# Copying overlapping windows of a batched sequence into a dense output

A Trainium2 kernel in Tile, and a series of changes to it. Each change is traced through the code, then its result is given.

Each output window is two neighbouring 32-row blocks of `x`, so the kernel consists of DMA copies only. The scalar queue stages 11 of the 32 batches through six SBUF tiles: it loads 128 blocks into a tile and stores them twice, as first and second halves, ordered by the semaphores `loaded` and `stored`. Every staged batch but the last stores all 128 rows each time, so one row spills into window 0 of the next batch and one into window 126 of the batch before. The sync queue copies the other 21 batches from DRAM to DRAM: 112 windows of each at once, and the other 15, where one of them holds a spilled row, only after `wait_stored`. The direct copies and the last staged stores are counted on `done`, which the sync queue awaits at its full total.

## The reference

~~~python
import numpy as np
def setup_inputs():
    batch, length, dim = (32, 4096, 256)
    window_size = 64
    stride = 32
    return {'x': np.random.randn(batch, length, dim).astype(np.float32), 'window_size': window_size, 'stride': stride}
def reference(x: np.ndarray, window_size: int, stride: int) -> np.ndarray:
    batch, length, dim = x.shape
    n_windows = (length - window_size) // stride + 1
    result = np.zeros((batch, n_windows, window_size, dim), dtype=np.float32)
    for i in range(n_windows):
        start = i * stride
        result[:, i] = x[:, start:start + window_size].copy()
    return result
import numpy as _np_drawn
_drawn = setup_inputs
def setup_inputs():
    _np_drawn.random.seed(210685406)
    return _drawn()
~~~

## The kernel

This version passes the check below.

~~~python
from contextlib import ExitStack
import concourse.bass as bass
import concourse.tile as tile
from concourse import mybir
from concourse._compat import with_exitstack
DIRECT, IN, OUT = 32768, 16384, 16384
class Copier:
    def __init__(self, nc, tc, x, out, B, L, D, W, S, n_win):
        assert W == 2 * S and L % S == 0
        self.nc, self.tc, self.x, self.out = nc, tc, x, out
        self.B = B
        self.blk = S * D
        self.nb = L // S
        self.nw = n_win
        self.total = 0
        self.done = tc.alloc_semaphore("done")
    def xap(self, block, dims):
        return bass.AP(self.x.tensor, self.x.offset + block * self.blk, dims)
    def oap(self, elem, dims):
        return bass.AP(self.out.tensor, self.out.offset + elem, dims)
    def count(self, dma):
        dma.then_inc(self.done, 16)
        self.total += 16
    def windows(self, q, b, w0, n, half=None):
        blk = self.blk
        size = 2 * blk if half is None else blk
        off = blk if half else 0
        self.count(
            q.dma_start(
                out=self.oap((b * self.nw + w0) * 2 * blk + off, [[2 * blk, n], [1, size]]),
                in_=bass.AP(
                    self.x.tensor,
                    self.x.offset + (b * self.nb + w0) * blk + off,
                    [[blk, n], [1, size]],
                ),
                max_dma_last_dim=DIRECT,
            )
        )
    def load(self, q, t, b):
        return q.dma_start(
            out=t[:, :], in_=self.xap(b * self.nb, [[self.blk, self.nb], [1, self.blk]]),
            max_dma_last_dim=IN,
        )
    def store(self, q, t, b, half, p0=0, n=None):
        blk = self.blk
        n = self.nb if n is None else n
        w = b * self.nw + p0 - half
        return q.dma_start(
            out=self.oap(w * 2 * blk + half * blk, [[2 * blk, n], [1, blk]]),
            in_=t[p0 : p0 + n, :],
            max_dma_last_dim=OUT,
        )
class Staging:
    def __init__(self, c, pool, dtype, batches, bufs):
        self.c, self.batches = c, batches
        self.tiles = [pool.tile([128, c.blk], dtype, name=f"xb{i}") for i in range(bufs)]
        self.loaded = [c.tc.alloc_semaphore(f"loaded{i}") for i in range(bufs)]
        self.stored = [c.tc.alloc_semaphore(f"stored{i}") for i in range(bufs)]
    def load(self, q, g):
        n, i = divmod(g, len(self.tiles))
        if n:
            q.wait_ge(self.stored[i], 32 * n)
        self.c.load(q, self.tiles[i], self.batches[g]).then_inc(self.loaded[i], 16)
    def store(self, q, g):
        n, i = divmod(g, len(self.tiles))
        q.wait_ge(self.loaded[i], 16 * (n + 1))
        if g == len(self.batches) - 1:
            for half, p0, rows in ((0, 0, 112), (0, 112, 15), (1, 1, 15), (1, 16, 112)):
                self.c.count(self.c.store(q, self.tiles[i], self.batches[g], half, p0, rows))
            return
        for half in (0, 1):
            self.c.store(q, self.tiles[i], self.batches[g], half).then_inc(self.stored[i], 16)
    def wait_stored(self, q, g):
        n, i = divmod(g, len(self.tiles))
        q.wait_ge(self.stored[i], 32 * (n + 1))
    def run(self, q):
        bufs = len(self.tiles)
        for first in range(0, len(self.batches), bufs):
            group = range(first, min(first + bufs, len(self.batches)))
            for g in group:
                self.load(q, g)
            for g in group:
                self.store(q, g)
@with_exitstack
def kernel_body(
    ctx: ExitStack,
    tc: tile.TileContext,
    x: bass.AP,
    window_size: bass.AP,
    stride: bass.AP,
    out: bass.AP,
):
    nc = tc.nc
    W, S = int(window_size), int(stride)
    B, L, D = x.shape
    n_win = (L - W) // S + 1
    assert out.shape == (B, n_win, W, D)
    c = Copier(nc, tc, x, out, B, L, D, W, S, n_win)
    staged = [*range(1, B - 3, 3), B - 2]
    direct = [b for b in range(B) if b not in staged]
    pool = ctx.enter_context(tc.tile_pool(name="xb", bufs=1))
    st = Staging(c, pool, x.dtype, staged, 6)
    ring_d, ring_s = nc.sync, nc.scalar
    spilled = staged[:-1]
    def rest(b):
        for n in (b - 1, b + 1):
            if n in spilled:
                st.wait_stored(ring_d, spilled.index(n))
        c.windows(ring_d, b, 0 if b - 1 in spilled else 112, 15)
    with tc.tile_critical():
        st.run(ring_s)
        free = [b for b in direct if b - 1 not in spilled and b + 1 not in spilled]
        direct = free + [b for b in direct if b not in free]
        late = 8
        for i, b in enumerate(direct):
            w0 = 15 if b - 1 in spilled else 0
            for j in range(7):
                if j % 3 == 1 or (j == 3 and i % 5 != 2):
                    c.windows(ring_d, b, w0 + 16 * j, 16, 0)
                    c.windows(ring_d, b, w0 + 16 * j, 16, 1)
                else:
                    c.windows(ring_d, b, w0 + 16 * j, 16)
            if b in free:
                rest(b)
            elif i >= len(free) + late:
                rest(direct[i - late])
        for b in direct[-late:]:
            rest(b)
        ring_d.wait_ge(c.done, c.total)
_INS = ['x', 'window_size', 'stride']
_OUTS = [((32, 127, 64, 256), 'float32')]
_NUMBERS = {'window_size': 64, 'stride': 32}
def kernel(**inputs):
    import numpy as _np
    import concourse.bacc as _bacc
    import concourse.tile as _tile
    from concourse import mybir as _mybir
    from concourse.bass_utils import run_bass_kernel_spmd as _run
    nc = _bacc.Bacc("TRN2", target_bir_lowering=False, num_devices=1)
    arrays, args = {}, []
    for name in _INS:
        if name in _NUMBERS:
            args.append(_NUMBERS[name])
            continue
        a = _np.ascontiguousarray(inputs[name])
        if a.dtype.kind in "iu":
            a = a.astype(_np.int64)
        arrays[f"in_{name}_dram"] = a
        args.append(nc.dram_tensor(f"in_{name}_dram", a.shape, _mybir.dt.from_np(a.dtype), kind="ExternalInput").ap())
    for i, (shape, dtype) in enumerate(_OUTS):
        dt = _mybir.dt.from_np(_np.dtype(dtype))
        args.append(nc.dram_tensor(f"out_{i}_dram", shape, dt, kind="ExternalOutput").ap())
    with _tile.TileContext(nc) as tc:
        kernel_body(tc, *args)
    r = _run(nc, [arrays], core_ids=[0])
    got = tuple(r.results[0][f"out_{i}_dram"] for i in range(len(_OUTS)))
    return got[0]
~~~

## The check

Each version is built for the chip and then run in the instruction-level simulator with its race detector on. The run must end, and the outputs must be finite and agree with the reference within bounds. A version can fail by a data race (a PSUM bank conflict among them), a semaphore race, a deadlock, NaN or inf, wrong values, a read of memory that it has not written, or a refusal by the build. The simulator fills memory that was never written with NaN and refuses most reads of bytes that still belong to an earlier tile. Tile gives a tile its slot at its first write; tiles of one tag take their slots in the order in which the code first writes them, while other ready work may be reordered; a deadlock over slots is found when the kernel is built.

## Change 1, to the kernel above

This one passes the check and is taken as given; some later changes start from it.

~~~diff
--- before.py
+++ after.py
@@ -4,6 +4,7 @@
 from concourse import mybir
 from concourse._compat import with_exitstack
 DIRECT, IN, OUT = 32768, 16384, 16384
+PIECES = (32768, 16384,)
 class Copier:
     def __init__(self, nc, tc, x, out, B, L, D, W, S, n_win):
         assert W == 2 * S and L % S == 0
@@ -21,11 +22,14 @@
     def count(self, dma):
         dma.then_inc(self.done, 16)
         self.total += 16
-    def windows(self, q, b, w0, n, half=None):
+    def count_last(self, dma):
+        dma.then_inc(self.last, 16)
+        self.last_total += 16
+    def windows(self, q, b, w0, n, half=None, piece=DIRECT, count=None):
         blk = self.blk
         size = 2 * blk if half is None else blk
         off = blk if half else 0
-        self.count(
+        (count or self.count)(
             q.dma_start(
                 out=self.oap((b * self.nw + w0) * 2 * blk + off, [[2 * blk, n], [1, size]]),
                 in_=bass.AP(
~~~

## Change 2, on top of change 1

~~~diff
--- before.py
+++ after.py
@@ -4,7 +4,6 @@
 from concourse import mybir
 from concourse._compat import with_exitstack
 DIRECT, IN, OUT = 32768, 16384, 16384
-PIECES = (32768, 16384,)
 class Copier:
     def __init__(self, nc, tc, x, out, B, L, D, W, S, n_win):
         assert W == 2 * S and L % S == 0
@@ -22,9 +21,6 @@
     def count(self, dma):
         dma.then_inc(self.done, 16)
         self.total += 16
-    def count_last(self, dma):
-        dma.then_inc(self.last, 16)
-        self.last_total += 16
     def windows(self, q, b, w0, n, half=None, piece=DIRECT, count=None):
         blk = self.blk
         size = 2 * blk if half is None else blk
@@ -37,7 +33,7 @@
                     self.x.offset + (b * self.nb + w0) * blk + off,
                     [[blk, n], [1, size]],
                 ),
-                max_dma_last_dim=DIRECT,
+                max_dma_last_dim=piece,
             )
         )
     def load(self, q, t, b):
@@ -106,30 +102,48 @@
     st = Staging(c, pool, x.dtype, staged, 6)
     ring_d, ring_s = nc.sync, nc.scalar
     spilled = staged[:-1]
-    def rest(b):
-        for n in (b - 1, b + 1):
-            if n in spilled:
-                st.wait_stored(ring_d, spilled.index(n))
-        c.windows(ring_d, b, 0 if b - 1 in spilled else 112, 15)
+    waits = {b: [g for g, n in enumerate(spilled) if abs(n - b) == 1] for b in direct}
+    per, loads, stores = 6, 6 * 17, 34
+    def first(b):
+        return 0 if b - 1 not in spilled else 8 if len(waits[b]) == 2 else 15
+    def rest_parts(b):
+        if len(waits[b]) == 2:
+            return [(0, 8), (120, 7)]
+        return [(0 if b - 1 in spilled else 112, 15)]
+    def stored_turn(b):
+        return max(
+            [(g // per) * (loads + per * stores) + loads + (g % per + 1) * stores for g in waits[b]],
+            default=0,
+        )
     with tc.tile_critical():
         st.run(ring_s)
-        free = [b for b in direct if b - 1 not in spilled and b + 1 not in spilled]
-        direct = free + [b for b in direct if b not in free]
-        late = 8
-        for i, b in enumerate(direct):
-            w0 = 15 if b - 1 in spilled else 0
+        turns = share = 0
+        rests = []
+        def rest(slack):
+            nonlocal turns
+            for b in list(rests):
+                if turns >= stored_turn(b) + slack:
+                    rests.remove(b)
+                    for g in waits[b]:
+                        st.wait_stored(ring_d, g)
+                    for w, n in rest_parts(b):
+                        c.windows(ring_d, b, w, n)
+                        turns += 3
+        for b in direct:
             for j in range(7):
-                if j % 3 == 1 or (j == 3 and i % 5 != 2):
-                    c.windows(ring_d, b, w0 + 16 * j, 16, 0)
-                    c.windows(ring_d, b, w0 + 16 * j, 16, 1)
+                at = turns % (loads + per * stores)
+                share += 12 if at < loads else 9
+                if share >= 12:
+                    share -= 12
+                    turns += 4
+                    c.windows(ring_d, b, first(b) + 16 * j, 16, 0)
+                    c.windows(ring_d, b, first(b) + 16 * j, 16, 1)
                 else:
-                    c.windows(ring_d, b, w0 + 16 * j, 16)
-            if b in free:
-                rest(b)
-            elif i >= len(free) + late:
-                rest(direct[i - late])
-        for b in direct[-late:]:
-            rest(b)
+                    turns += 3
+                    c.windows(ring_d, b, first(b) + 16 * j, 16)
+            rests.append(b)
+            rest(34)
+        rest(-10000)
         ring_d.wait_ge(c.done, c.total)
 _INS = ['x', 'window_size', 'stride']
 _OUTS = [((32, 127, 64, 256), 'float32')]
~~~

The change drops `PIECES` and `count_last`, passes `piece` to the DMA, and holds remainder windows in a `rests` list that `rest(slack)` issues by an estimated turn count. Two things are to be checked: whether `first` and `rest_parts` together cover all 127 windows of each direct batch, and whether every remainder is issued, after its neighbours' `stored` waits, by the end of `rest(-10000)`.

`staged` is 1, 4, ..., 28 and 30, and `spilled` leaves out 30, so each of the 21 direct batches has at most one index in `waits`. Where `b - 1` is spilled, `first` gives 15: seven passes of 16 windows write windows 15 to 126, and `rest_parts` adds (0, 15). Otherwise they write 0 to 111 and the remainder is (112, 15). Both make 127, and a spilled row, at window 0 or window 126, always lies in the remainder.

`rests.append(b)` takes every direct batch, and `rest` removes one only as it issues it. The largest `stored_turn` belongs to g = 9: 306 + 102 + 136 = 544. With a slack of -10000 every batch still listed meets the test. Ahead of each remainder that holds a spilled row, `st.wait_stored(ring_d, g)` asks for 32 or 64 on `stored[i]`. A tile's second batch is loaded only after its first 32, so the counts cannot mix. `ring_s` waits on nothing from `ring_d`, and `done` is awaited at the full `c.total`.

Verdict: it passes the check.

Result: the version passed the check.

## Change 3, on top of change 2

~~~diff
--- before.py
+++ after.py
@@ -4,6 +4,7 @@
 from concourse import mybir
 from concourse._compat import with_exitstack
 DIRECT, IN, OUT = 32768, 16384, 16384
+PIECES = (32768,)
 class Copier:
     def __init__(self, nc, tc, x, out, B, L, D, W, S, n_win):
         assert W == 2 * S and L % S == 0
@@ -14,6 +15,8 @@
         self.nw = n_win
         self.total = 0
         self.done = tc.alloc_semaphore("done")
+        self.last = tc.alloc_semaphore("last")
+        self.last_total = 0
     def xap(self, block, dims):
         return bass.AP(self.x.tensor, self.x.offset + block * self.blk, dims)
     def oap(self, elem, dims):
@@ -21,6 +24,9 @@
     def count(self, dma):
         dma.then_inc(self.done, 16)
         self.total += 16
+    def count_last(self, dma):
+        dma.then_inc(self.last, 16)
+        self.last_total += 16
     def windows(self, q, b, w0, n, half=None, piece=DIRECT, count=None):
         blk = self.blk
         size = 2 * blk if half is None else blk
@@ -110,41 +116,44 @@
         if len(waits[b]) == 2:
             return [(0, 8), (120, 7)]
         return [(0 if b - 1 in spilled else 112, 15)]
-    def stored_turn(b):
-        return max(
-            [(g // per) * (loads + per * stores) + loads + (g % per + 1) * stores for g in waits[b]],
-            default=0,
-        )
+    soft = tc.alloc_semaphore("soft")
+    soft_total = 0
+    near = tc.alloc_semaphore("near")
+    def mark(dma):
+        dma.then_inc(near, 16)
+    def count_soft(dma):
+        nonlocal soft_total
+        dma.then_inc(soft, 16)
+        soft_total += 16
     with tc.tile_critical():
         st.run(ring_s)
         turns = share = 0
         rests = []
-        def rest(slack):
-            nonlocal turns
-            for b in list(rests):
-                if turns >= stored_turn(b) + slack:
-                    rests.remove(b)
-                    for g in waits[b]:
-                        st.wait_stored(ring_d, g)
-                    for w, n in rest_parts(b):
-                        c.windows(ring_d, b, w, n)
-                        turns += 3
+        todo = 7 * len(direct)
         for b in direct:
             for j in range(7):
                 at = turns % (loads + per * stores)
-                share += 12 if at < loads else 9
+                share += 9 if at < loads else 3
                 if share >= 12:
                     share -= 12
                     turns += 4
                     c.windows(ring_d, b, first(b) + 16 * j, 16, 0)
-                    c.windows(ring_d, b, first(b) + 16 * j, 16, 1)
+                    c.windows(ring_d, b, first(b) + 16 * j, 16, 1, count=mark if todo == 3 else None)
                 else:
                     turns += 3
-                    c.windows(ring_d, b, first(b) + 16 * j, 16)
+                    c.windows(ring_d, b, first(b) + 16 * j, 16, count=mark if todo == 3 else None)
+                todo -= 1
             rests.append(b)
-            rest(34)
-        rest(-10000)
+        ring_r = nc.gpsimd
+        ring_r.wait_ge(near, 16)
+        for i, b in enumerate(sorted(rests, key=lambda b: max(waits[b], default=0))):
+            for g in waits[b]:
+                st.wait_stored(ring_r, g)
+            for w, n in rest_parts(b):
+                c.windows(ring_r, b, w, n, None, PIECES[i % 1], count_soft)
         ring_d.wait_ge(c.done, c.total)
+        ring_d.wait_ge(soft, soft_total)
+        ring_d.wait_ge(c.last, c.last_total)
 _INS = ['x', 'window_size', 'stride']
 _OUTS = [((32, 127, 64, 256), 'float32')]
 _NUMBERS = {'window_size': 64, 'stride': 32}
~~~

The change moves the remainder windows to `nc.gpsimd` behind a `near` semaphore, counts them on `soft`, and adds `last` with a closing wait, leaving `Staging.store` on `count`. Two things are to be checked: whether exactly one DMA raises `near` to the 16 that `ring_r` awaits, and whether the closing waits on `done`, `soft` and `last` cover every outstanding write and can be met.

`todo` starts at 7 * 21 = 147 and falls by one per pass, so `todo == 3` holds once, in batch 31 at `j` = 4. Either branch then gives `count=mark` to one `windows` call, and `(count or self.count)` hands it that DMA. `near` receives 16, the value in `ring_r.wait_ge(near, 16)`. The DMA is on `ring_d`, which has no wait ahead of its closing ones, so it is issued.

`done` carries the other direct copies and the four stores of batch 30, and `count` adds each of them to `c.total`. The 21 remainders go through `count_soft`, which makes `soft_total` 336. No line calls `count_last`, so the wait on `last` is for 0 and is met at once. The marked copy is outside `c.total`, but the remainders are issued only after `near` is 16, so the wait on `soft` covers it. The spilling stores are covered too: `ring_r` calls `st.wait_stored` for all ten spilled batches before it overwrites their spilled rows. `ring_s` waits only on `loaded` and `stored`, so every total is reached.

Verdict: it passes the check.

Result: the version passed the check.

## Change 4, on top of change 2

~~~diff
--- before.py
+++ after.py
@@ -4,6 +4,7 @@
 from concourse import mybir
 from concourse._compat import with_exitstack
 DIRECT, IN, OUT = 32768, 16384, 16384
+PIECES = (32768, 16384,)
 class Copier:
     def __init__(self, nc, tc, x, out, B, L, D, W, S, n_win):
         assert W == 2 * S and L % S == 0
@@ -14,6 +15,8 @@
         self.nw = n_win
         self.total = 0
         self.done = tc.alloc_semaphore("done")
+        self.last = tc.alloc_semaphore("last")
+        self.last_total = 0
     def xap(self, block, dims):
         return bass.AP(self.x.tensor, self.x.offset + block * self.blk, dims)
     def oap(self, elem, dims):
@@ -21,6 +24,9 @@
     def count(self, dma):
         dma.then_inc(self.done, 16)
         self.total += 16
+    def count_last(self, dma):
+        dma.then_inc(self.last, 16)
+        self.last_total += 16
     def windows(self, q, b, w0, n, half=None, piece=DIRECT, count=None):
         blk = self.blk
         size = 2 * blk if half is None else blk
@@ -66,7 +72,7 @@
         q.wait_ge(self.loaded[i], 16 * (n + 1))
         if g == len(self.batches) - 1:
             for half, p0, rows in ((0, 0, 112), (0, 112, 15), (1, 1, 15), (1, 16, 112)):
-                self.c.count(self.c.store(q, self.tiles[i], self.batches[g], half, p0, rows))
+                self.c.count_last(self.c.store(q, self.tiles[i], self.batches[g], half, p0, rows))
             return
         for half in (0, 1):
             self.c.store(q, self.tiles[i], self.batches[g], half).then_inc(self.stored[i], 16)
@@ -96,7 +102,7 @@
     n_win = (L - W) // S + 1
     assert out.shape == (B, n_win, W, D)
     c = Copier(nc, tc, x, out, B, L, D, W, S, n_win)
-    staged = [*range(1, B - 3, 3), B - 2]
+    staged = [*range(1, B - 3, 3), B - 2, 0]
     direct = [b for b in range(B) if b not in staged]
     pool = ctx.enter_context(tc.tile_pool(name="xb", bufs=1))
     st = Staging(c, pool, x.dtype, staged, 6)
@@ -110,25 +116,16 @@
         if len(waits[b]) == 2:
             return [(0, 8), (120, 7)]
         return [(0 if b - 1 in spilled else 112, 15)]
-    def stored_turn(b):
-        return max(
-            [(g // per) * (loads + per * stores) + loads + (g % per + 1) * stores for g in waits[b]],
-            default=0,
-        )
+    soft = tc.alloc_semaphore("soft")
+    soft_total = 0
+    def count_soft(dma):
+        nonlocal soft_total
+        dma.then_inc(soft, 16)
+        soft_total += 16
     with tc.tile_critical():
         st.run(ring_s)
         turns = share = 0
         rests = []
-        def rest(slack):
-            nonlocal turns
-            for b in list(rests):
-                if turns >= stored_turn(b) + slack:
-                    rests.remove(b)
-                    for g in waits[b]:
-                        st.wait_stored(ring_d, g)
-                    for w, n in rest_parts(b):
-                        c.windows(ring_d, b, w, n)
-                        turns += 3
         for b in direct:
             for j in range(7):
                 at = turns % (loads + per * stores)
@@ -142,9 +139,16 @@
                     turns += 3
                     c.windows(ring_d, b, first(b) + 16 * j, 16)
             rests.append(b)
-            rest(34)
-        rest(-10000)
+        ring_r = nc.gpsimd
+        ring_r.wait_ge(c.done, c.total - 16 * 3)
+        for i, b in enumerate(sorted(rests, key=lambda b: max(waits[b], default=0))):
+            for g in waits[b]:
+                st.wait_stored(ring_r, g)
+            for w, n in rest_parts(b):
+                c.windows(ring_r, b, w, n, None, PIECES[i % 2], count_soft)
         ring_d.wait_ge(c.done, c.total)
+        ring_d.wait_ge(soft, soft_total)
+        ring_d.wait_ge(c.last, c.last_total)
 _INS = ['x', 'window_size', 'stride']
 _OUTS = [((32, 127, 64, 256), 'float32')]
 _NUMBERS = {'window_size': 64, 'stride': 32}
~~~

The change stages batch 0 last, counts its stores on `last`, and issues remainders from `nc.gpsimd` after a wait on `done`. Two things are to be checked: whether the wait for `c.total - 16 * 3` is a sound wait on a semaphore raised by many DMAs in flight, and whether batch 1's spill into batch 0 lands before batch 0's own stores.

At `ring_r.wait_ge(c.done, c.total - 16 * 3)`, `c.total` holds 16 for every copy on `ring_d`: 20 batches times 7, plus one per split. No wait on `ring_d` separates these copies, so all of them can be in flight on `done`, and the awaited value is 48 short of their sum. The Trainium skill ("DMA: Bandwidth & Descriptors") states that up to 16 engines each add 1 as they finish and that completion is not FIFO per issuing engine. The missing 48 can be any three copies, or one engine's share of 48 copies. Many sets of increments meet the wait, and it shows no particular copy finished: a semaphore race on `done`.

Batch 1 is g = 0 and batch 0 is g = 11, both on `ring_s`. The load of g = 6 waits for 32 on `stored[0]`, both stores of batch 1, ahead of batch 0's stores, so that order holds. The remainders wait on `stored` and write windows that no direct copy writes. A chip's output would not be harmed; the check's rule is broken.

Verdict: it fails with a semaphore race.

Result: the version failed with a semaphore race.

~~~text
SemaphoreRace: Pool (I-381) waits for semaphore $100 done >= 4080, which can be met by SP (I-122) (incremented it to 16), SP (I-123) (incremented it to 32), SP (I-124) (incremented it to 48), SP (I-125) (incremented it to 64), SP (I-126) (incremented it to 80), SP (I-127) (incremented it to 96), SP (I-128) (incremented it to 112), SP (I-129) (incremented it to 128), SP (I-130) (incremented it to 144), SP (I-131) (incremented it to 160), SP (I-132) (incremented it to 176), SP (I-133) (incremented it to 192), SP (I-134) (incremented it to 208), SP (I-135) (incremented it to 224), SP (I-136) (incremented it to 240), SP (I-137) (incremented it to 256), SP (I-138) (incremented it to 272), SP (I-139) (incremented it to 288), SP (I-140) (incremented it to 304), SP (I-141) (incremented it to 320), SP (I-142) (incremented it to 336), SP (I-143) (incremented it to 352), SP (I-144) (incremented it to 368), SP (I-145) (incremented it to 384), SP (I-146) (incremented it to 400), SP (I-147) (incremented it to 416), SP (I-148) (incremented it to 432), SP (I-149) (incremented it to 448), SP (I-150) (incremented it to 464), SP (I-151) (incremented it to 480), SP (I-152) (incremented it to 496), SP (I-153) (incremented it to 512), SP (I-154) (incremented it to 528), SP (I-155) (incremented it to 5 [cut]
~~~

## Change 5, on top of change 2

~~~diff
--- before.py
+++ after.py
@@ -33,7 +33,7 @@
                     self.x.offset + (b * self.nb + w0) * blk + off,
                     [[blk, n], [1, size]],
                 ),
-                max_dma_last_dim=piece,
+                max_dma_last_dim=DIRECT,
             )
         )
     def load(self, q, t, b):
@@ -96,7 +96,7 @@
     n_win = (L - W) // S + 1
     assert out.shape == (B, n_win, W, D)
     c = Copier(nc, tc, x, out, B, L, D, W, S, n_win)
-    staged = [*range(1, B - 3, 3), B - 2]
+    staged = [*range(1, B - 3, 3), B - 2, 0]
     direct = [b for b in range(B) if b not in staged]
     pool = ctx.enter_context(tc.tile_pool(name="xb", bufs=1))
     st = Staging(c, pool, x.dtype, staged, 6)
~~~

The change appends batch 0 to `staged`, which makes batch 30 a spilled batch, and fixes `max_dma_last_dim` in `windows` at `DIRECT`. Two things are to be checked: whether batch 1's spilled second-half row lands before batch 0's own stores overwrite it, and whether `first` and `rest_parts` cover batches 29 and 31 fully once batch 30 spills into both.

Batch 1 is g = 0. Its half-1 store starts at w = 127 - 1, so block 0 goes to half 1 of window 126 of batch 0. Batch 0 is g = 11, in the second group on the same `ring_s`. That group opens with the load of g = 6, which waits for 32 on `stored[0]`, the full count of batch 1's two stores. The Trainium skill ("DMA: Bandwidth & Descriptors") says that a semaphore wait happens on the issuing sequencer before dispatch. Batch 0's stores therefore follow the landed spill, and (1, 16, 112) rewrites half 1 of windows 15 to 126.

Batch 30 is g = 10, and `waits[29]` is [9, 10]. `first` gives 8, so the copies write windows 8 to 119, and `rest_parts` adds 0 to 7 and 120 to 126: 127 windows, with both spilled rows in the remainder. `waits[31]` is [10], which gives 15 to 126 and 0 to 14. `stored[4]` gets 32 from g = 4 and 32 from g = 10, the 64 that `wait_stored` asks. `piece` always held `DIRECT`, so the DMA limit is the same.

Verdict: it passes the check.

Result: the version passed the check.

## Change 6, on top of change 2

~~~diff
--- before.py
+++ after.py
@@ -4,6 +4,7 @@
 from concourse import mybir
 from concourse._compat import with_exitstack
 DIRECT, IN, OUT = 32768, 16384, 16384
+PIECES = (32768, 16384,)
 class Copier:
     def __init__(self, nc, tc, x, out, B, L, D, W, S, n_win):
         assert W == 2 * S and L % S == 0
@@ -14,6 +15,8 @@
         self.nw = n_win
         self.total = 0
         self.done = tc.alloc_semaphore("done")
+        self.last = tc.alloc_semaphore("last")
+        self.last_total = 0
     def xap(self, block, dims):
         return bass.AP(self.x.tensor, self.x.offset + block * self.blk, dims)
     def oap(self, elem, dims):
@@ -21,6 +24,9 @@
     def count(self, dma):
         dma.then_inc(self.done, 16)
         self.total += 16
+    def count_last(self, dma):
+        dma.then_inc(self.last, 16)
+        self.last_total += 16
     def windows(self, q, b, w0, n, half=None, piece=DIRECT, count=None):
         blk = self.blk
         size = 2 * blk if half is None else blk
@@ -66,7 +72,7 @@
         q.wait_ge(self.loaded[i], 16 * (n + 1))
         if g == len(self.batches) - 1:
             for half, p0, rows in ((0, 0, 112), (0, 112, 15), (1, 1, 15), (1, 16, 112)):
-                self.c.count(self.c.store(q, self.tiles[i], self.batches[g], half, p0, rows))
+                self.c.count_last(self.c.store(q, self.tiles[i], self.batches[g], half, p0, rows))
             return
         for half in (0, 1):
             self.c.store(q, self.tiles[i], self.batches[g], half).then_inc(self.stored[i], 16)
@@ -110,25 +116,20 @@
         if len(waits[b]) == 2:
             return [(0, 8), (120, 7)]
         return [(0 if b - 1 in spilled else 112, 15)]
-    def stored_turn(b):
-        return max(
-            [(g // per) * (loads + per * stores) + loads + (g % per + 1) * stores for g in waits[b]],
-            default=0,
-        )
+    soft = tc.alloc_semaphore("soft")
+    soft_total = 0
+    near = tc.alloc_semaphore("near")
+    def mark(dma):
+        dma.then_inc(near, 16)
+    def count_soft(dma):
+        nonlocal soft_total
+        dma.then_inc(soft, 16)
+        soft_total += 16
     with tc.tile_critical():
         st.run(ring_s)
         turns = share = 0
         rests = []
-        def rest(slack):
-            nonlocal turns
-            for b in list(rests):
-                if turns >= stored_turn(b) + slack:
-                    rests.remove(b)
-                    for g in waits[b]:
-                        st.wait_stored(ring_d, g)
-                    for w, n in rest_parts(b):
-                        c.windows(ring_d, b, w, n)
-                        turns += 3
+        todo = 7 * len(direct)
         for b in direct:
             for j in range(7):
                 at = turns % (loads + per * stores)
@@ -137,14 +138,22 @@
                     share -= 12
                     turns += 4
                     c.windows(ring_d, b, first(b) + 16 * j, 16, 0)
-                    c.windows(ring_d, b, first(b) + 16 * j, 16, 1)
+                    c.windows(ring_d, b, first(b) + 16 * j, 16, 1, count=mark if todo == 3 else None)
                 else:
                     turns += 3
-                    c.windows(ring_d, b, first(b) + 16 * j, 16)
+                    c.windows(ring_d, b, first(b) + 16 * j, 16, count=mark if todo == 3 else None)
+                todo -= 1
             rests.append(b)
-            rest(34)
-        rest(-10000)
+        ring_r = nc.gpsimd
+        ring_r.wait_ge(near, 16)
+        for i, b in enumerate(sorted(rests, key=lambda b: max(waits[b], default=0))):
+            for g in waits[b]:
+                st.wait_stored(ring_r, g)
+            for w, n in rest_parts(b):
+                c.windows(ring_r, b, w, n, None, PIECES[i % 2], count_soft)
         ring_d.wait_ge(c.done, c.total)
+        ring_d.wait_ge(soft, soft_total)
+        ring_d.wait_ge(c.last, c.last_total)
 _INS = ['x', 'window_size', 'stride']
 _OUTS = [((32, 127, 64, 256), 'float32')]
 _NUMBERS = {'window_size': 64, 'stride': 32}
~~~

The change issues remainders from `nc.gpsimd` after a `near` wait, alternates their `PIECES` size, and counts them on `soft` and the final staged stores on `last`. Two things are to be checked: whether the single DMA marked at `todo == 3` raises `near` to 16, and whether each remainder write follows the `stored` increments of the spills that it overwrites.

`todo` is 147 at the first pass and falls by one per pass, so it equals 3 only in batch 31 at `j` = 4. A split pass marks the second half, an unsplit pass its single copy. `(count or self.count)` calls `mark`, and `near` gets the 16 that `ring_r` awaits. The marked copy stays out of `c.total`, so `done` can reach its total without it.

The ten spilled batches have direct batches on both sides: 20 of the 21 entries in `rests` hold one index in `waits`, and batch 31 holds none. `ring_r` calls `st.wait_stored(ring_r, g)` before the copy: 32 for g below 6, 64 for g = 6 to 9. A tile's second batch is loaded only after its first 32, so the value stands for that batch's own stores. The spilled rows, at windows 0 and 126, lie inside (0, 15) and (112, 15). `PIECES[i % 2]` reaches only `max_dma_last_dim`, so the addresses are unaffected. The closing waits ask for all of `done`, 336 on `soft` from 21 remainders, and 64 on `last` from four stores; the wait on `soft` also covers the marked copy, because the remainders are issued after the wait on `near`.

Verdict: it passes the check.

Result: the version passed the check.

## Change 7, on top of change 2

~~~diff
--- before.py
+++ after.py
@@ -4,6 +4,7 @@
 from concourse import mybir
 from concourse._compat import with_exitstack
 DIRECT, IN, OUT = 32768, 16384, 16384
+PIECES = (32768,)
 class Copier:
     def __init__(self, nc, tc, x, out, B, L, D, W, S, n_win):
         assert W == 2 * S and L % S == 0
@@ -14,6 +15,8 @@
         self.nw = n_win
         self.total = 0
         self.done = tc.alloc_semaphore("done")
+        self.last = tc.alloc_semaphore("last")
+        self.last_total = 0
     def xap(self, block, dims):
         return bass.AP(self.x.tensor, self.x.offset + block * self.blk, dims)
     def oap(self, elem, dims):
@@ -21,6 +24,9 @@
     def count(self, dma):
         dma.then_inc(self.done, 16)
         self.total += 16
+    def count_last(self, dma):
+        dma.then_inc(self.last, 16)
+        self.last_total += 16
     def windows(self, q, b, w0, n, half=None, piece=DIRECT, count=None):
         blk = self.blk
         size = 2 * blk if half is None else blk
@@ -66,7 +72,7 @@
         q.wait_ge(self.loaded[i], 16 * (n + 1))
         if g == len(self.batches) - 1:
             for half, p0, rows in ((0, 0, 112), (0, 112, 15), (1, 1, 15), (1, 16, 112)):
-                self.c.count(self.c.store(q, self.tiles[i], self.batches[g], half, p0, rows))
+                self.c.count_last(self.c.store(q, self.tiles[i], self.batches[g], half, p0, rows))
             return
         for half in (0, 1):
             self.c.store(q, self.tiles[i], self.batches[g], half).then_inc(self.stored[i], 16)
@@ -110,41 +116,44 @@
         if len(waits[b]) == 2:
             return [(0, 8), (120, 7)]
         return [(0 if b - 1 in spilled else 112, 15)]
-    def stored_turn(b):
-        return max(
-            [(g // per) * (loads + per * stores) + loads + (g % per + 1) * stores for g in waits[b]],
-            default=0,
-        )
+    soft = tc.alloc_semaphore("soft")
+    soft_total = 0
+    near = tc.alloc_semaphore("near")
+    def mark(dma):
+        dma.then_inc(near, 16)
+    def count_soft(dma):
+        nonlocal soft_total
+        dma.then_inc(soft, 16)
+        soft_total += 16
     with tc.tile_critical():
         st.run(ring_s)
         turns = share = 0
         rests = []
-        def rest(slack):
-            nonlocal turns
-            for b in list(rests):
-                if turns >= stored_turn(b) + slack:
-                    rests.remove(b)
-                    for g in waits[b]:
-                        st.wait_stored(ring_d, g)
-                    for w, n in rest_parts(b):
-                        c.windows(ring_d, b, w, n)
-                        turns += 3
+        todo = 7 * len(direct)
         for b in direct:
             for j in range(7):
                 at = turns % (loads + per * stores)
-                share += 12 if at < loads else 9
+                share += 9 if at < loads else 3
                 if share >= 12:
                     share -= 12
                     turns += 4
                     c.windows(ring_d, b, first(b) + 16 * j, 16, 0)
-                    c.windows(ring_d, b, first(b) + 16 * j, 16, 1)
+                    c.windows(ring_d, b, first(b) + 16 * j, 16, 1, count=mark if todo == 3 else None)
                 else:
                     turns += 3
-                    c.windows(ring_d, b, first(b) + 16 * j, 16)
+                    c.windows(ring_d, b, first(b) + 16 * j, 16, count=mark if todo == 3 else None)
+                todo -= 1
             rests.append(b)
-            rest(34)
-        rest(-10000)
+        ring_r = nc.gpsimd
+        ring_r.wait_ge(near, 16)
+        for i, b in enumerate(sorted(rests, key=lambda b: max(waits[b], default=0))):
+            for g in waits[b]:
+                st.wait_stored(ring_r, g)
+            for w, n in rest_parts(b):
+                c.windows(ring_r, b, w, n, None, PIECES[i % 1], count_soft)
         ring_d.wait_ge(c.done, c.total)
+        ring_d.wait_ge(soft, soft_total)
+        ring_d.wait_ge(c.last, c.last_total)
 _INS = ['x', 'window_size', 'stride']
 _OUTS = [((32, 127, 64, 256), 'float32')]
 _NUMBERS = {'window_size': 64, 'stride': 32}
~~~

The change issues remainders from `nc.gpsimd` after a `near` wait, counts them on `soft`, counts the final staged stores on `last`, and splits fewer direct copies into halves. Two things are to be checked: whether `ring_r` waits for every neighbouring spill in `stored` before overwriting it, and whether `done`, `near`, `soft` and `last` together account for every DMA not counted on `loaded` or `stored`.

`waits` gives one index to each of the 20 direct batches beside a spilled batch and none to batch 31. `ring_r` runs `st.wait_stored(ring_r, g)` for that index before the batch's `windows` call. It asks for 32 on `stored[i]` for g = 0 to 5 and 64 for g = 6 to 9, and the load of g + 6 into a tile first waits for that tile's 32. Both stores of the neighbour have then landed, and the remainder, windows 0 to 14 or 112 to 126, contains the spilled row.

The direct copies number 147 plus one per split, whatever the `share` steps of 9 and 3 select. All but one are counted on `done` and in `c.total`. The one at `todo == 3` goes through `mark`, so `near` reaches 16 and `ring_r` proceeds. The 21 remainders give `soft_total` 336, and the four stores of batch 30 give `last_total` 64. `ring_d` awaits `done`, `soft` and `last` in full. The marked copy is covered because the remainders on `soft` are issued after the wait on `near`. No DMA is left uncounted or unawaited.

Verdict: it passes the check.

Result: the version passed the check.

## Change 8, on top of change 2

~~~diff
--- before.py
+++ after.py
@@ -4,6 +4,7 @@
 from concourse import mybir
 from concourse._compat import with_exitstack
 DIRECT, IN, OUT = 32768, 16384, 16384
+PIECES = (32768,)
 class Copier:
     def __init__(self, nc, tc, x, out, B, L, D, W, S, n_win):
         assert W == 2 * S and L % S == 0
@@ -14,6 +15,8 @@
         self.nw = n_win
         self.total = 0
         self.done = tc.alloc_semaphore("done")
+        self.last = tc.alloc_semaphore("last")
+        self.last_total = 0
     def xap(self, block, dims):
         return bass.AP(self.x.tensor, self.x.offset + block * self.blk, dims)
     def oap(self, elem, dims):
@@ -21,6 +24,9 @@
     def count(self, dma):
         dma.then_inc(self.done, 16)
         self.total += 16
+    def count_last(self, dma):
+        dma.then_inc(self.last, 16)
+        self.last_total += 16
     def windows(self, q, b, w0, n, half=None, piece=DIRECT, count=None):
         blk = self.blk
         size = 2 * blk if half is None else blk
@@ -66,7 +72,7 @@
         q.wait_ge(self.loaded[i], 16 * (n + 1))
         if g == len(self.batches) - 1:
             for half, p0, rows in ((0, 0, 112), (0, 112, 15), (1, 1, 15), (1, 16, 112)):
-                self.c.count(self.c.store(q, self.tiles[i], self.batches[g], half, p0, rows))
+                self.c.count_last(self.c.store(q, self.tiles[i], self.batches[g], half, p0, rows))
             return
         for half in (0, 1):
             self.c.store(q, self.tiles[i], self.batches[g], half).then_inc(self.stored[i], 16)
@@ -110,29 +116,20 @@
         if len(waits[b]) == 2:
             return [(0, 8), (120, 7)]
         return [(0 if b - 1 in spilled else 112, 15)]
-    def stored_turn(b):
-        return max(
-            [(g // per) * (loads + per * stores) + loads + (g % per + 1) * stores for g in waits[b]],
-            default=0,
-        )
+    soft = tc.alloc_semaphore("soft")
+    soft_total = 0
+    def count_soft(dma):
+        nonlocal soft_total
+        dma.then_inc(soft, 16)
+        soft_total += 16
     with tc.tile_critical():
         st.run(ring_s)
         turns = share = 0
         rests = []
-        def rest(slack):
-            nonlocal turns
-            for b in list(rests):
-                if turns >= stored_turn(b) + slack:
-                    rests.remove(b)
-                    for g in waits[b]:
-                        st.wait_stored(ring_d, g)
-                    for w, n in rest_parts(b):
-                        c.windows(ring_d, b, w, n)
-                        turns += 3
         for b in direct:
             for j in range(7):
                 at = turns % (loads + per * stores)
-                share += 12 if at < loads else 9
+                share += 9 if at < loads else 2
                 if share >= 12:
                     share -= 12
                     turns += 4
@@ -142,9 +139,16 @@
                     turns += 3
                     c.windows(ring_d, b, first(b) + 16 * j, 16)
             rests.append(b)
-            rest(34)
-        rest(-10000)
+        ring_r = nc.gpsimd
+        ring_r.wait_ge(c.done, c.total - 16 * 3)
+        for i, b in enumerate(sorted(rests, key=lambda b: max(waits[b], default=0))):
+            for g in waits[b]:
+                st.wait_stored(ring_r, g)
+            for w, n in rest_parts(b):
+                c.windows(ring_r, b, w, n, None, PIECES[i % 1], count_soft)
         ring_d.wait_ge(c.done, c.total)
+        ring_d.wait_ge(soft, soft_total)
+        ring_d.wait_ge(c.last, c.last_total)
 _INS = ['x', 'window_size', 'stride']
 _OUTS = [((32, 127, 64, 256), 'float32')]
 _NUMBERS = {'window_size': 64, 'stride': 32}
~~~

The change issues remainders from `nc.gpsimd` after a wait on `done`, counts them on `soft` and the final staged stores on `last`, and splits fewer direct copies. Two things are to be checked: whether each remainder is ordered after the spills it overwrites by its `stored` waits, and whether the wait for `c.total - 16 * 3` is sound on a semaphore raised by many DMAs in flight.

`waits` holds one index for each direct batch beside a spilled one, and `ring_r` calls `st.wait_stored(ring_r, g)` before that batch's remainder. The value, 32 or 64, is both stores of the neighbour, because a tile's second batch is loaded only after its first 32. The remainder contains window 0 or window 126, where the spilled row lies, so this order holds.

`done` is raised by the copies on `ring_d` alone: 147, plus one per split, with no wait between them. `ring_r.wait_ge(c.done, c.total - 16 * 3)` asks for 48 less than their sum. The Trainium skill ("DMA: Bandwidth & Descriptors") says that the engines of one DMA finish independently and post +1 each, and that two DMAs in flight on one semaphore can fill each other's count. The absent 48 can be three whole copies or single engine shares of many, so the wait can be met by different sets and identifies none. That is a semaphore race on `done`. The remainders touch no window of the direct copies, so on a chip no output byte depends on this wait; only the check's rule is broken.

Verdict: it fails with a semaphore race.

Result: the version failed with a semaphore race.

~~~text
SemaphoreRace: Pool (I-321) waits for semaphore $100 done >= 3200, which can be met by SP (I-117) (incremented it to 16), SP (I-118) (incremented it to 32), SP (I-119) (incremented it to 48), SP (I-120) (incremented it to 64), SP (I-121) (incremented it to 80), SP (I-122) (incremented it to 96), SP (I-123) (incremented it to 112), SP (I-124) (incremented it to 128), SP (I-125) (incremented it to 144), SP (I-126) (incremented it to 160), SP (I-127) (incremented it to 176), SP (I-128) (incremented it to 192), SP (I-129) (incremented it to 208), SP (I-130) (incremented it to 224), SP (I-131) (incremented it to 240), SP (I-132) (incremented it to 256), SP (I-133) (incremented it to 272), SP (I-134) (incremented it to 288), SP (I-135) (incremented it to 304), SP (I-136) (incremented it to 320), SP (I-137) (incremented it to 336), SP (I-138) (incremented it to 352), SP (I-139) (incremented it to 368), SP (I-140) (incremented it to 384), SP (I-141) (incremented it to 400), SP (I-142) (incremented it to 416), SP (I-143) (incremented it to 432), SP (I-144) (incremented it to 448), SP (I-145) (incremented it to 464), SP (I-146) (incremented it to 480), SP (I-147) (incremented it to 496), SP (I-148) (incremented it to 512), SP (I-149) (incremented it to 528), SP (I-150) (incremented it to 5 [cut]
~~~

## Change 9, on top of change 1

~~~diff
--- before.py
+++ after.py
@@ -15,6 +15,8 @@
         self.nw = n_win
         self.total = 0
         self.done = tc.alloc_semaphore("done")
+        self.last = tc.alloc_semaphore("last")
+        self.last_total = 0
     def xap(self, block, dims):
         return bass.AP(self.x.tensor, self.x.offset + block * self.blk, dims)
     def oap(self, elem, dims):
@@ -37,7 +39,7 @@
                     self.x.offset + (b * self.nb + w0) * blk + off,
                     [[blk, n], [1, size]],
                 ),
-                max_dma_last_dim=DIRECT,
+                max_dma_last_dim=piece,
             )
         )
     def load(self, q, t, b):
@@ -70,7 +72,7 @@
         q.wait_ge(self.loaded[i], 16 * (n + 1))
         if g == len(self.batches) - 1:
             for half, p0, rows in ((0, 0, 112), (0, 112, 15), (1, 1, 15), (1, 16, 112)):
-                self.c.count(self.c.store(q, self.tiles[i], self.batches[g], half, p0, rows))
+                self.c.count_last(self.c.store(q, self.tiles[i], self.batches[g], half, p0, rows))
             return
         for half in (0, 1):
             self.c.store(q, self.tiles[i], self.batches[g], half).then_inc(self.stored[i], 16)
~~~

The change allocates `last` and `last_total`, passes `piece` to the DMA in `windows`, and counts the final staged batch's four stores with `count_last` instead of `count`. Two things are to be checked: whether those four stores are known to have landed before the kernel ends, and whether `c.total` still matches the increments that reach `done`.

The four stores of batch 30 are the last DMAs that `ring_s` issues. Through `count_last` each adds 16 to `last`, 64 in all. No `wait_ge` names `c.last`, and `last_total` is only ever added to. The single closing wait, `ring_d.wait_ge(c.done, c.total)`, concerns a semaphore that these stores do not raise. No wait on either queue therefore orders the end of the kernel after them: their output rows are not known to have landed. When the semaphore is cleared behind the kernel body, the four increments can still arrive after the clear. That is a semaphore race on `last`.

`done` is raised only by `windows`, and no caller passes `count`, so `self.count` handles every copy. There are 147 passes, 42 extra halves from `j % 3 == 1`, 17 from `j == 3` and 21 remainders: 227 copies, so `c.total` is 3632 and matches the increments. That wait is sound, but it vouches for nothing on `last`. `piece` is `DIRECT` in every call.

Verdict: it fails with a semaphore race.

Result: the version failed with a semaphore race.

~~~text
SemaphoreRace: Pool (I-403) clears semaphore 101:last from 64 to 0 but is not ordered after these increments of it, which may then land after it:
  Activation (I-113) (incremented it to 16)
  Activation (I-114) (incremented it to 32)
  Activation (I-115) (incremented it to 48)
  Activation (I-116) (incremented it to 64)
~~~
